# A change to a kernel

A Trainium2 kernel in Tile. Each change is traced through the code before it is run; then its result is given, and at the end why.

## The inputs

From the reference program:

~~~python
D_MODEL = 1024
BATCH = 1
SEQ = 2048
DEPTH = 1
CTX_LEN = 256
GRID_W = 64
EPS = 1e-6
NEG_INF = -1e30
GDN_HEADS = 4
GDN_DK = 128
GDN_DV = 128
GDN_QKV = GDN_HEADS * (2 * GDN_DK + GDN_DV)
GDN_WIDTH = GDN_HEADS * GDN_DV
SHORT_CONV = 5
CHUNK = 64
ATT_HEADS = 8
ATT_KV_HEADS = 2
ATT_GROUP = ATT_HEADS // ATT_KV_HEADS
ATT_HD = 64
ATT_WIDTH = ATT_HEADS * ATT_HD
ATT_KV_WIDTH = ATT_KV_HEADS * ATT_HD
WINDOW = 128
ATT_BLOCK = 128
ROPE_BASE = 10000.0
AXIS_DIM = ATT_HD // 2
STATE_SIZES = (GDN_QKV, 2 * GDN_HEADS, 2 * GDN_HEADS, ATT_KV_WIDTH, ATT_KV_WIDTH)
REST_SIZES = (GDN_WIDTH, ATT_WIDTH, ATT_WIDTH, D_MODEL, D_MODEL)
N_STATE = GDN_QKV + 4 * GDN_HEADS + 2 * ATT_KV_WIDTH
N_IN = N_STATE + GDN_WIDTH + 2 * ATT_WIDTH + 2 * D_MODEL
kernel_name = 'hybrid_gdn_swa_prefix_dit'
_drawn_inputs = setup_inputs
def setup_inputs(seed: int = 0) -> dict:
    key = jax.random.key(seed)
    ks = jax.random.split(key, 18)
    f32 = jnp.float32
    def nrm(k, shape, s):
        return jax.random.normal(k, shape, f32) * s
    x = nrm(ks[0], (BATCH, SEQ, D_MODEL), 1.0)
    c = nrm(ks[1], (BATCH, D_MODEL), 1.0)
    ctx = nrm(ks[2], (BATCH, CTX_LEN, D_MODEL), 1.0)
    c_ctx = nrm(ks[3], (D_MODEL,), 1.0)
    norm_w = 1.0 + nrm(ks[4], (DEPTH, D_MODEL), 0.02)
    w_mod = nrm(ks[5], (DEPTH, D_MODEL, 3 * D_MODEL), 0.5 * D_MODEL ** -0.5)
    b_mod = nrm(ks[6], (DEPTH, 3 * D_MODEL), 0.01)
    w_in = nrm(ks[7], (DEPTH, D_MODEL, N_IN), D_MODEL ** -0.5)
    conv_w = nrm(ks[8], (DEPTH, SHORT_CONV, GDN_QKV), SHORT_CONV ** -0.5)
    a_log = jnp.log(jax.random.uniform(ks[9], (DEPTH, 2, GDN_HEADS), f32, 1.0, 16.0))
    dt = jnp.exp(jax.random.uniform(ks[10], (DEPTH, 2, GDN_HEADS), f32, math.log(1e-3), math.log(1e-1)))
    dt_bias = dt + jnp.log(-jnp.expm1(-dt))
    gdn_norm_w = 1.0 + nrm(ks[11], (DEPTH, GDN_DV), 0.02)
    q_norm_w = 1.0 + nrm(ks[12], (DEPTH, ATT_HD), 0.02)
    k_norm_w = 1.0 + nrm(ks[13], (DEPTH, ATT_HD), 0.02)
    sink = nrm(ks[14], (DEPTH, ATT_HEADS), 0.5)
    w_proj_a = nrm(ks[15], (DEPTH, GDN_WIDTH, D_MODEL), GDN_WIDTH ** -0.5)
    w_proj_b = nrm(ks[16], (DEPTH, ATT_WIDTH, D_MODEL), ATT_WIDTH ** -0.5)
    w_out = nrm(ks[17], (DEPTH, D_MODEL, D_MODEL), D_MODEL ** -0.5)
    return {'x': x, 'c': c, 'ctx': ctx, 'c_ctx': c_ctx, 'norm_w': norm_w, 'w_mod': w_mod,
            'b_mod': b_mod, 'w_in': w_in, 'conv_w': conv_w, 'a_log': a_log, 'dt_bias': dt_bias,
            'gdn_norm_w': gdn_norm_w, 'q_norm_w': q_norm_w, 'k_norm_w': k_norm_w, 'sink': sink,
            'w_proj_a': w_proj_a, 'w_proj_b': w_proj_b, 'w_out': w_out}
def setup_inputs(seed=0):
    import zlib
    import numpy as np
    out = dict(_drawn_inputs(seed))
    spreads = {}
    factors = {'ctx': 7.737,
     'c_ctx': 3.769,
     'norm_w': 8.0,
     'b_mod': 8.0,
     'a_log': 3.843,
     'gdn_norm_w': 8.0,
     'q_norm_w': 8.0,
     'k_norm_w': 8.0,
     'sink': 8.0}
    for name, (base, spread) in spreads.items():
        noise = np.random.default_rng([zlib.crc32(name.encode()), seed]).standard_normal(out[name].shape)
        drawn = base * np.exp(spread * noise) if base else spread * noise
        out[name] = jnp.asarray(drawn.astype(out[name].dtype))
    for name, factor in factors.items():
        out[name] = (out[name] * factor).astype(out[name].dtype)
    return out
~~~

## The kernel

This version passes the check below. Parts that the changes do not touch are left out, as marked.

~~~python
from contextlib import ExitStack, nullcontext
import numpy as np
import concourse.bass as bass
import concourse.tile as tile
from concourse import mybir
F32 = mybir.dt.float32
F32R = mybir.dt.float32r
BF16 = mybir.dt.bfloat16
AF = mybir.ActivationFunctionType
ALU = mybir.AluOpType
AX = mybir.AxisListType
PSUM = bass.MemoryType.PSUM
DRAM = bass.MemoryType.DRAM
L, LC, D = 2048, 256, 1024
KT = D // 128
NB, NCB = L // 128, LC // 128
NC = NB + NCB
H = 4
EPS = 1e-6
C_ST, C_QB = 1536, 2320
C_ZA, C_ZB, C_GA, C_GB = 1808, 2832, 3344, 4368
NST = 272
VB, SB, KB = 1, 1, 1
def f32(ap):
    return ap.bitcast(F32)
def hybrid(tc, ins, out, dbg=None, upto=9):
    nc = tc.nc
    V, S, G, T = nc.vector, nc.scalar, nc.gpsimd, nc.tensor
    ctx = ExitStack()
    with ctx:
        _hybrid(ctx, tc, nc, V, S, G, T, ins, out, dbg, upto)
def _hybrid(ctx, tc, nc, V, S, G, T, ins, out, dbg, upto):
    dma = nc.sync.dma_start
    adma = nc.scalar.dma_start
    dram = ctx.enter_context(tc.tile_pool(name="dram", bufs=1, space=DRAM))
    cst = ctx.enter_context(tc.tile_pool(name="cst", bufs=1))
    pers = ctx.enter_context(tc.tile_pool(name="pers", bufs=1))
    def dscr(name, shape, dt=F32):
        return dram.tile(shape, dt, name=name)
    def mem(tag):
        if dbg is not None:
            print("MEM", tag, tile.free_sbuf_bytes_per_partition(tc))
    def dump(name, t):
        if dbg is not None and name in dbg:
            dma(dbg[name], t)
    ident = cst.tile([128, 128], F32, name="ident")
    dma(ident, ins["k_mats"][0])
    identr = cst.tile([128, 128], F32R, name="identr")
    V.tensor_copy(identr, ident)
    w_in = ins["w_in"][0]
    expo = cst.tile([128, 2], F32, name="expo")
    V.memset(expo[:, 0:1], -0.5)
    V.memset(expo[:, 1:2], 0.5)
    def rsq(o, x, j=0):
        G.tensor_tensor(o, x, expo[:, j:j + 1].to_broadcast(list(x.shape)), op=ALU.pow)
    modA = pers.tile([128, KT, 2], F32, name="modA")
    modB = pers.tile([128, KT, 2], F32, name="modB")
    silc = pers.tile([128, KT, 2], F32, name="silc")
    bg = pers.tile([128, NC, 16], F32, name="bg")
    al = pers.tile([128, 8], F32, name="al")
    dtb = pers.tile([128, 8], F32, name="dtb")
    rstd = pers.tile([128, NC], F32, name="rstd")
    beta = pers.tile([128, NC, 8], F32, name="beta")
    g = pers.tile([128, NC, 8], F32, name="g")
    ghi = pers.tile([128, NC, 8], F32R, name="ghi")
    glo = pers.tile([128, NC, 8], F32R, name="glo")
# ... lines 67 to 88 left out
    ysp = many("ysp", 4, [128, KT, 512])
# ... lines 90 to 92 left out
    def hpool(name, groups):
        p = tc.tile_pool(name=name, bufs=1, side="right", reuse_waits="tile")
        hpools.append(p)
        p_ = p.__enter__()
        for gi in groups:
            n = LC if gi == 4 else 512
            hh[gi] = p_.tile([128, KT, n], F32R, name=f"hh{gi}", tag=f"hh{gi}")
            hl[gi] = p_.tile([128, KT, n], F32R, name=f"hl{gi}", tag=f"hl{gi}")
        return p_
# ... lines 102 to 105 left out
    def psum_phase(side, **banks):
        if pst[side]:
            pst[side][0].__exit__(None, None, None)
            pst[side] = None
        if banks:
            pst["n"] += 1
            pool = tc.tile_pool(name=f"ps{pst['n']}", bufs=1, space=PSUM, side=side, reuse_waits="tile")
            pst[side] = (pool, pool.__enter__(), banks)
            for tag, n in banks.items():
                pst[side][1].tile([128, 1024 if tag == "sc" else 512], F32, name=f"{tag}_", tag=tag, bufs=n)
    def psum(tag, shape, dt=F32, name=None):
        _, p, banks = pst["left" if tag in pst["left"][2] else "right"]
        return p.tile(shape, dt, name=name or tag, tag=tag, bufs=banks[tag])
    def acc(shape, dt=F32, name="acc"):
        return psum("acc", shape, dt, name)
    psum_phase("left", acc=3)
    psum_phase("right", hps=4, kt=1)
    def hsrc(c):
        if c < NCB:
            return hh[4][:, :, c * 128:c * 128 + 128], hl[4][:, :, c * 128:c * 128 + 128]
        b = c - NCB
        o = (b % 4) * 128
        return hh[b // 4][:, :, o:o + 128], hl[b // 4][:, :, o:o + 128]
    def scalars1():
# ... lines 130 to 133 left out
        V.tensor_scalar(beta, beta, 1.0, None, op0=ALU.add)
        V.reciprocal(beta, beta)
        buf = py.tile([128, 516], F32, name="spb", tag="y", bufs=4)
# ... lines 137 to 140 left out
        V.tensor_scalar(d, e, 2.0, None, op0=ALU.add)
        V.reciprocal(d, d)
        V.tensor_tensor(e, e, d, op=ALU.mult)
        V.tensor_tensor(d, e, e, op=ALU.mult)
        p = py.tile([128, 512], F32, name="spp", tag="cacc")[:, 0:144].rearrange("p (c n) -> p c n", n=8)
# ... lines 146 to 149 left out
        V.tensor_tensor(p, p, e, op=ALU.mult)
        V.tensor_scalar(xx, xx, 0.0, None, op0=ALU.max)
        V.scalar_tensor_tensor(p, p, 2.0, xx, op0=ALU.mult, op1=ALU.add)
        V.tensor_tensor(g, p, al.unsqueeze(1).to_broadcast(sh), op=ALU.mult)
        V.tensor_copy(ghi, g)
        V.tensor_tensor(glo, g, f32(ghi), op=ALU.subtract)
    def decays(pool, matr, c, le, ge):
        dps = psum("gps", [128, H, 128], name="dps")
        n = 0
        for d, m in ((0, le), (1, ge)):
            for gx in (ghi, glo):
                gm = (pool.tile([128, H, 128], F32R, name="gm", bufs=2) if n < 2 else pb.tile([128, H, 128], F32R, name="gm", tag="dtl", bufs=1) if n == 2 else pb.tile([128, H, 128], F32R, name="gm", tag="st"))
# ... lines 162 to 169 left out
        dt = pb.tile([128, H, 128], F32, name="dt", tag="o")
        S.activation(dt, dps, AF.Exp)
        adma(Dsp[c], dt)
    def mod_gate(pool, ones):
        for n in range(2):
            cs_ = slice(2 * D + n * 512, 2 * D + n * 512 + 512)
            gacc = pool.tile([128, 512], F32, name="gacc", bufs=1)
            for k in range(KT):
                wm = pool.tile([128, 512], F32, name="wmg", bufs=2)
# ... lines 179 to 186 left out
            grow = ev.tile([1, 512], F32, name="grow", tag="rt")
# ... lines 188 to 192 left out
    def weights(src, kt, by_act=False):
        wh = wq.tile([128, KT, 128], F32R, name="wh")
        wl = wq.tile([128, KT, 128], F32R, name="wl")
        for k in range(0, kt, 4):
            wr = wq.tile([128, 4, 128], F32, name="wr", bufs=2)
            dma(wr, src[k * 128:(k + 4) * 128].rearrange("(k p) c -> p k c", p=128))
            if by_act:
                S.copy(wh[:, k:k + 4], wr)
            else:
                G.tensor_scalar(wh[:, k:k + 4], wr, 1.0, 1.0, op0=ALU.mult, op1=ALU.mult)
            V.tensor_tensor(wl[:, k:k + 4], wr, f32(wh[:, k:k + 4]), op=ALU.subtract)
        return wh, wl
    ORDER = [8, 9, 10, 11, 4, 5, 6, 7]
    if True:
        px_ = tc.tile_pool(name="p0x", bufs=4, reuse_waits="tile")
        px = px_.__enter__()
        pm_ = tc.tile_pool(name="p0m", bufs=1, side="right", reuse_waits="tile")
        pm = pm_.__enter__()
        rows = pm.tile([40, 128], F32, name="rows")
# ... lines 212 to 216 left out
        craw = pm.tile([128, 40], F32, name="craw")
# ... lines 218 to 220 left out
        ct = pm.tile([128, KT, 2], F32, name="ct")
        S.activation(ct, cc_, AF.Tanh, scale=0.5)
        V.scalar_tensor_tensor(ct, ct, 1.0, cc_, op0=ALU.add, op1=ALU.mult)
        V.tensor_scalar(silc, ct, 0.5, None, op0=ALU.mult)
        sil4 = pm.tile([128, KT, 4], F32R, name="sil4")
        V.tensor_copy(sil4[:, :, 0:2], silc)
        V.tensor_tensor(sil4[:, :, 2:4], silc, f32(sil4[:, :, 0:2]), op=ALU.subtract)
        sel = pm.tile([4, 2], F32, name="sel")
        V.tensor_tensor(sel, ident[0:4, 0:2], ident[0:4, 2:4], op=ALU.add)
        def load_x(c):
            xt = px.tile([128, D], F32, name="xt")
            src = ins["ctx"][0, c * 128:(c + 1) * 128] if c < NCB else ins["x"][0, (c - NCB) * 128:(c - NCB + 1) * 128]
            dma(xt, src)
            return xt
        def norm_x(c, xt):
            ss = px.tile([128, 2], F32, name="ss")
            for j in range(2):
                junk = px.tile([128, 512], BF16, name="junk", bufs=1)
# ... lines 239 to 241 left out
                else:
                    junk2 = px.tile([128, 512], BF16, name="junk2", bufs=1)
# ... lines 244 to 248 left out
        modT = pm.tile([128, 16, 2], F32, name="modT")
        for j in range(2):
            mps = [psum("acc" if n == 0 else "hps", [4, 512], name=f"mps{n}") for n in range(2)]
            for k in range(KT):
                wm = pm.tile([128, D], F32, name="wm", bufs=7)
                wm_dma = dma(wm, ins["w_mod"][0, k * 128:(k + 1) * 128, j * D:j * D + D])
                wmh = pm.tile([128, D], F32R, name="wmh", bufs=2)
                wml = pm.tile([128, D], F32R, name="wml", bufs=2)
# ... lines 257 to 266 left out
            mrow = pm.tile([4, D], F32, name="mrow", tag="wm", bufs=7)
# ... lines 268 to 278 left out
        def make_h(xts, hi, lo, cc):
            n = len(xts) * 128
            for k in range(0, KT, 2):
                h32 = px.tile([128, 2, 256], F32, name="h32", bufs=2)
                for i in range(2):
                    ps = psum("hps", [128, 512])
                    for j, xt in enumerate(xts):
                        T.transpose(ps[:, j * 128:(j + 1) * 128], xt[:, (k + i) * 128:(k + i + 1) * 128], ident)
                    S.activation(h32[:, i, :n], ps[:, :n], AF.Identity, scale=modA[:, k + i, cc:cc + 1],
                                 bias=modB[:, k + i, cc:cc + 1])
                G.tensor_scalar(hi[:, k:k + 2], h32[:, :, :n], 1.0, 1.0, op0=ALU.mult, op1=ALU.mult)
                V.tensor_tensor(lo[:, k:k + 2], h32[:, :, :n], f32(hi[:, k:k + 2]), op=ALU.subtract)
# ... lines 291 to 293 left out
        pa_ = tc.tile_pool(name="p1a", bufs=2, side="right", reuse_waits="tile")
        pa = pa_.__enter__()
        pw_ = tc.tile_pool(name="p1w", bufs=1, side="right", reuse_waits="tile")
        pw = pw_.__enter__()
        make_h(pre, hh[4], hl[4], 1)
        def tm_weights(col, n):
            wh = pw.tile([128, KT, NST], F32R, name="wh", tag="wh")
            wl = pw.tile([128, KT, NST], F32R, name="wl", tag="wl")
            for k in range(KT):
                wr = pw.tile([128, NST], F32, name="wr", tag="wr", bufs=3)
                dma(wr[:, :n], w_in[k * 128:(k + 1) * 128, col:col + n])
                S.copy(wh[:, k, :n], wr[:, :n])
                V.tensor_tensor(wl[:, k, :n], wr[:, :n], f32(wh[:, k, :n]), op=ALU.subtract)
            return wh[:, :, :n], wl[:, :, :n]
        def tm_dense(c, wh, wl, n):
            ps = acc([128, 512], name="tmps")
            xh, xl = hsrc(c)
            for k in range(KT):
                T.matmul(ps[:, :n], lhsT=xh[:, k], rhs=wh[:, k], start=k == 0, stop=False)
                T.matmul(ps[:, :n], lhsT=xl[:, k], rhs=wh[:, k], start=False, stop=False)
                T.matmul(ps[:, :n], lhsT=xh[:, k], rhs=wl[:, k], start=False, stop=k == KT - 1)
            return ps[:, :n]
# ... lines 316 to 320 left out
        def norm_w(pool, nm):
            wn = pool.tile([128, 2, 64], F32, name="wn", bufs=1)
            with tc.issue_after(wm_dma.ins):
                dma(wn[:, 0], ins[nm].to_broadcast([128, 64]))
            x, y = (wn[:, j].rearrange("p (a h f) -> p a h f", a=2, h=2) for j in range(2))
            G.tensor_copy(y[:, :, 0], x[:, :, 1])
            G.tensor_copy(y[:, :, 1], x[:, :, 0])
            return wn
        wn = norm_w(pa, "k_norm_w")
        def qk_norm_rope(pool, bufs, ps, nh, c, wn):
            ps = ps.rearrange("p (h d) -> p h d", d=64)
            sq = pool.tile([128, 4, 64], F32, name="sq", tag="sq", bufs=bufs)
            S.activation(sq[:, :nh], ps, AF.Square)
            ss = pool.tile([128, 4], F32, name="ssn", bufs=bufs)
# ... lines 335 to 337 left out
            xn = pool.tile([128, 4, 64], F32, name="xn", bufs=bufs)[:, :nh]
# ... lines 339 to 343 left out
            cw = pool.tile([128, 2, 64], F32, name="cw", bufs=bufs)
# ... lines 345 to 347 left out
            t2 = pool.tile([128, 4, 64], F32, name="t2", tag="sq", bufs=bufs)[:, :nh]
# ... lines 349 to 356 left out
        def state_pair(c, pss):
            vst = pa.tile([128, 2, 2, 2, 64], F32R, name="vst", bufs=VB)
            sq = pa.tile([128, 4, 64], F32, name="sq", bufs=SB)
# ... lines 360 to 366 left out
            ss = pa.tile([128, 4], F32, name="ssn")
# ... lines 368 to 370 left out
            xn = pa.tile([128, 4, 64], F32, name="xn", bufs=SB)
# ... lines 372 to 377 left out
            else:
                cw = pa.tile([128, 2, 2, 64], F32, name="cw")
# ... lines 380 to 382 left out
                t2 = pa.tile([128, 4, 64], F32, name="t2", tag="sq", bufs=SB)
# ... lines 384 to 392 left out
            kh = pa.tile([128, 4, 2, 2, 64], F32R, name="kh", bufs=KB)
# ... lines 394 to 396 left out
            ks = pa.tile([128, 2, 2, 2, 128], F32, name="ks", bufs=KB)
# ... lines 398 to 405 left out
        def q_block(pool, c, hv, ps, wn):
            y = qk_norm_rope(pool, 2, ps, 4, c, wn)
            qh = pb.tile([128, 4, 2, 64], F32R, name="qh", tag="st")
            S.copy(qh[:, :, 0], y)
            V.tensor_tensor(qh[:, :, 1], y, f32(qh[:, :, 0]), op=ALU.subtract)
            kt = psum("zt", [128, 4, 128], F32R)
            for h in range(4):
                T.transpose(kt[:, h], qh[:, h].rearrange("p x d -> p (x d)"), identr)
            qs = pb.tile([128, 4, 128], F32, name="qs", tag="o")
            S.copy(qs, f32(kt))
            adma(Qsp[c - NCB, :, hv * 4:hv * 4 + 4], qs)
        mem("p1a")
        state_pair(0, [tm_dense(c, wh, wl, NST) for c in range(NCB)])
        for gi in range(8):
# ... lines 420 to 427 left out
            if gi == 7:
                px_.__exit__(None, None, None)
                wq_ = tc.tile_pool(name="wts", bufs=2, reuse_waits="tile")
# ... lines 431 to 437 left out
    pers2_ = tc.tile_pool(name="pers2", bufs=1)
    pers2 = pers2_.__enter__()
    mats = pers2.tile([128, 5, 128], F32, name="mats")
    dma(mats, ins["k_mats"][1:6].rearrange("m p c -> p m c"))
    le, ge, gt, lt, ones = (mats[:, j] for j in range(5))
    br = pers2.tile([128, NC, 8], F32, name="br")
    brs = pers2.tile([128, NC, 8], F32, name="brs")
    npre = pers2.tile([128, NC, 8], F32, name="npre")
    suf = pers2.tile([128, NC, 8], F32, name="suf")
    tot = pers2.tile([128, NC, 8], F32, name="tot")
    ssk = pers2.tile([128, NC, H], F32, name="ssk")
    rk2 = pers2.tile([128, NC, H], F32, name="rk2")
    rin = pers2.tile([128, NC, H], F32, name="rin")
    alpha = pers2.tile([128, NB, H], F32, name="alpha")
    cw = pers2.tile([128, 12, 5], F32, name="cw")
    def fm_dense(ps, w, xh, xl, kt=KT):
        wh, wl = w
        for k in range(kt):
            T.matmul(ps, lhsT=wh[:, k], rhs=xh[:, k], start=k == 0, stop=False)
            T.matmul(ps, lhsT=wh[:, k], rhs=xl[:, k], start=False, stop=False)
            T.matmul(ps, lhsT=wl[:, k], rhs=xh[:, k], start=False, stop=k == kt - 1)
    def scalars2(pool):
# ... lines 460 to 468 left out
        V.tensor_tensor(brs, br, suf, op=ALU.mult)
        for j in range(2):
            ps = psum("zt", [72, 128])
            T.transpose(ps, br[:, j * 9:j * 9 + 9].rearrange("p c d -> p (c d)"), ident)
            bt = pool.tile([72, 128], F32, name="bt", tag="st")
# ... lines 474 to 476 left out
    ev_ = tc.tile_pool(name="ev", bufs=2, reuse_waits="tile")
    ev = ev_.__enter__()
    py_ = tc.tile_pool(name="p1y", bufs=2, reuse_waits="tile")
    py = py_.__enter__()
    pb_ = tc.tile_pool(name="p1b", bufs=2, reuse_waits="tile")
# ... lines 482 to 485 left out
    def conv(y, m, n):
        a = py.tile([128, 512], F32, name="cacc")[:, :n]
        S.activation(a, y[:, 0:n], AF.Copy, scale=cw[:, m, 0:1])
        for t in range(1, 5):
            V.scalar_tensor_tensor(a, y[:, t:t + n], cw[:, m, t:t + 1], a, op0=ALU.mult, op1=ALU.add)
        S.activation(y[:, 0:n], a, AF.Tanh, scale=0.5)
        last_conv[0] = V.scalar_tensor_tensor(a, y[:, 0:n], 1.0, a, op0=ALU.add, op1=ALU.mult)
        return a
    def decay_of(h, c0, nn):
        dt = pb.tile([128, 4, 128], F32, name="dtl", bufs=1)[:, :nn]
        dma(dt, Dsp[c0:c0 + nn, :, h].rearrange("c p i -> p c i"))
        return dt
    def spill_blocks(d, t, c0, nn, h):
        for b in range(2):
            r = slice(b * 64, b * 64 + 64)
            dma(Nsp[d][c0:c0 + nn, h, b].rearrange("c r i -> r c i"), t[r, :, r])
        dma(offsp[d][c0:c0 + nn, :, h].rearrange("c r i -> r c i"), t[64:128, :, 0:64])
    def finish(m, z, c0, n):
# ... lines 504 to 508 left out
        if m < 4:
            dma(qTsp[h, :, b0 * 128:b0 * 128 + n], z)
            kT = pb.tile([128, 4, 128], F32, name="kTl", tag="st")
# ... lines 512 to 514 left out
        ps = psum("zt", [128, 4, 128])
        for j in range(nn):
            T.transpose(ps[:, j], zc[j], ident)
        if m < 8:
            dt = decay_of(h, c0, nn)
            for j in range(nn):
                junk = pb.tile([128, 128], BF16, name="junk", bufs=1)
# ... lines 522 to 526 left out
            p = pb.tile([128, 4, 128], F32, name="p", tag="o")[:, :nn]
# ... lines 528 to 532 left out
        if m >= 4:
            st = pb.tile([128, 4, 128], F32, name="st")[:, :nn]
            S.copy(st, ps[:, :nn])
            spill((ksp if m < 8 else vsp)[c0:c0 + nn, :, h], st)
        if 4 <= m < 8:
# ... lines 538 to 540 left out
            pt = pb.tile([128, 4, 128], F32, name="pt", tag="o")[:, :nn]
            S.copy(pt, pps[:, :nn])
            spill_blocks(0, pt, c0, nn, h)
    def qkv(order, after, w=None, beside=()):
        w = w or weights(w_in[:, order[0] * 128:order[0] * 128 + 128], KT)
        beside = iter(beside)
        for mi, m in enumerate(order):
# ... lines 548 to 550 left out
            for si, (xh, xl, c0, n) in enumerate(segs):
                ps = acc([128, 512], name="lps")[:, :n]
                fm_dense(ps, w, xh, xl)
                y = py.tile([128, 516], F32, name="y", bufs=4)
# ... lines 555 to 587 left out
    dc_ = tc.tile_pool(name="decay", bufs=1, side="right", reuse_waits="tile")
    dc = dc_.__enter__()
    def all_decays():
        matr = ev.tile([128, 4, 128], F32R, name="matr", tag="rt")[:, 0:2]
        V.tensor_copy(matr, mats[:, 2:4])
        scalars1()
        for c in range(NC):
            decays(dc, matr, c, le, ge)
            yield
# ... lines 597 to 601 left out
    def q_pass(pool):
        wn = norm_w(pool, "q_norm_w")
        for hv in range(2):
            wh = pool.tile([128, KT, 256], F32R, name="qwh", bufs=1)
            wl = pool.tile([128, KT, 256], F32R, name="qwl", bufs=1)
            col = C_QB + hv * 256
            for k in range(0, KT, 2):
                wr = wq.tile([128, 2, 256], F32, name="wrq", tag="wr")
# ... lines 610 to 616 left out
    with tc.tile_pool(name="q_pass", bufs=2, side="right", reuse_waits="tile") as pq:
        jobs = q_pass(pq)
        qkv([0, 1, 2, 3], None, None, jobs)
        for _ in jobs:
            pass
    bs_ = tc.tile_pool(name="base", bufs=1, side="right", reuse_waits="tile")
    bs = bs_.__enter__()
    def runs(chunks):
        out = []
        for i, c in enumerate(chunks):
            if out and c == out[-1][1] + out[-1][2]:
                out[-1][2] += 1
            else:
                out.append([i, c, 1])
        return out
    def base(si, npool, pool, fr, bk):
        n = 8 * len(fr)
        h1 = max(32, n)
        N = npool.tile([128, 64, 64], F32, name="N")
        nb = npool.tile([128, 64], F32, name="nb")
# ... lines 637 to 644 left out
        for q in range(4):
# ... lines 646 to 648 left out
            V.tensor_tensor(N[h1:h1 + n, r, 0:w], N[h1:h1 + n, r, 0:w],
                            nb[h1:h1 + n, r].unsqueeze(2).to_broadcast([n, 16, w]), op=ALU.mult)
        yield 9
        A = N[0:h1 + n]
        for m in range(1, 63):
            tmp = pool.tile([128, 1376], F32, name="btmp")
# ... lines 655 to 658 left out
            V.tensor_tensor(A[:, m + 1:, 0:m], A[:, m + 1:, 0:m], tv, op=ALU.add)
            yield 2 * (65 + 1.04 * r * m) / 1e3
        for q in range(4):
            r, w = slice(q * 16, q * 16 + 16), 64 - q * 16
# ... lines 663 to 665 left out
        for d, chunks in ((0, fr), (1, bk)):
            p0 = d * h1
            dma(Xset[d][si].rearrange("c h b r j -> (c h b) (r j)"), N[p0:p0 + n].rearrange("p r j -> p (r j)"))
            for ci, c in enumerate(chunks):
                Xsp[d][c] = Xset[d][si][ci]
        yield 1
    def base4(fr, bk):
        N = bs2.tile([128, 64, 64], F32, name="N")
        nb = bs2.tile([128, 64], F32, name="nb")
        buf = bs2.tile([128, 1376], F32, name="btmp")
        X = buf[:, 0:1024].rearrange("p (r s) -> p r s", s=16)
# ... lines 677 to 684 left out
        for q in range(4):
            G.memset(X[q * 32:q * 32 + 32].rearrange("p r s -> p (r s)")[:, 16 * q:16 * q + 976:65], 1.0)
        yield
        for q in range(4):
            r, w = slice(q * 16, q * 16 + 16), q * 16 + 16
            V.tensor_tensor(N[0:32, r, 0:w], N[0:32, r, 0:w], nc_[:, 0:w].unsqueeze(1).to_broadcast([32, 16, w]), op=ALU.mult)
            V.tensor_tensor(N[0:32, r, 0:w], N[0:32, r, 0:w], nb[0:32, r].unsqueeze(2).to_broadcast([32, 16, w]), op=ALU.mult)
        for q in range(1, 4):
            dma(N[q * 32:q * 32 + 32], N[0:32])
        yield
        for m in range(63):
            r, n = 63 - m, m // 4 + 1
# ... lines 697 to 700 left out
            if m % 6 == 5:
                yield
        for d, chunks in ((0, fr), (1, bk)):
            for ci, c in enumerate(chunks):
                for q in range(4):
                    p0 = q * 32 + d * 16 + ci * 8
                    dma(X4sp[d, ci, q], X[p0:p0 + 8])
        yield
    def rest(ev, m, by_act):
        col, dst, mm = ((C_ZA, zasp, m) if m < 4 else (C_ZB, zbsp, m - 4) if m < 8 else
                        (C_GA, gasp, m - 8) if m < 16 else (C_GB, gbsp, m - 16))
        w = weights(w_in[:, col + mm * 128:col + mm * 128 + 128], KT, by_act)
        return w, dst, mm
    def rest_run(ev, job, m, gi):
        w, dst, mm = job
        ps = acc([128, 512], name="rps")
        fm_dense(ps, w, hh[gi], hl[gi])
        t = ev.tile([128, 512], F32, name="rt", bufs=2)
        S.activation(t, ps, AF.Tanh, scale=0.5)
        if m < 8:
            V.scalar_tensor_tensor(t, t, 1.0, ps, op0=ALU.add, op1=ALU.mult)
        (dma if m < 8 else adma)(dst[gi][mm], t)
    BESIDE = 15
    PACE = -1
    NWO = 5
    LAT = lambda *cs: [NCB + c for c in cs]
# ... lines 727 to 730 left out
    def gates(ms, gis, beside=(), by_act=False):
        beside = iter(beside)
        job = rest(ev, ms[0], by_act)
        for i, m in enumerate(ms):
            for j, gi in enumerate(gis):
                rest_run(ev, job, m, gi)
                if j == 0:
                    nxt = rest(ev, ms[i + 1], by_act) if i + 1 < len(ms) else None
                    next(beside, None)
            job = nxt
    bs2_ = tc.tile_pool(name="base2", bufs=1, reuse_waits="tile")
    bs2 = bs2_.__enter__()
    with tc.tile_pool(name="gate", bufs=1, reuse_waits="tile") as gp:
        gates(list(range(24)), (2, 3), mod_gate(gp, ones), by_act=True)
    LAST = (LAT(14, 15), LAT(0, 1))
# ... lines 746 to 750 left out
    last_base = base4(*LAST)
    next(last_base)
    mem("r1a")
    bs_.__exit__(None, None, None)
# ... lines 755 to 757 left out
    def paced(i):
        return tc.issue_after(units_done[i]) if 0 <= i < len(units_done) else nullcontext()
    def att_consts(pool):
        kc = pool.tile([128, 2, 2, LC], F32R, name="kc")
        for h in range(2):
            dma(f32(kc[:, h]), Ksp[h, :, :, 0:LC].rearrange("x p t -> p x t"))
        vc = pool.tile([128, NCB, 2, 128], F32R, name="vc")
        dma(f32(vc), Vsp[0:NCB].rearrange("c p h x -> p c h x"))
        band = pool.tile([128, 9, 128], F32, name="band", bufs=1)
# ... lines 767 to 770 left out
        sk = pool.tile([128, 2, 8], F32, name="sk")
# ... lines 772 to 774 left out
    def attention(pool, big, blocks, cc):
        kc, vc, sk, band = cc
        def queries(n):
            lo_b, hi_b = max(n - 1, 0), min(n + 1, NB - 1)
            nw_ = hi_b - lo_b + 1
            W = nw_ * 128
            t0 = (NCB + lo_b) * 128
            qT = pool.tile([128, 8, 128], F32R, name="qT")
            dma(f32(qT), Qsp[n])
            kw = big.tile([128, 2, 2, 384], F32R, name="kw")
            for h in range(2):
                dma(f32(kw[:, h, :, :W]), Ksp[h, :, :, t0:t0 + W].rearrange("x p t -> p x t"))
            vw = pool.tile([128, 3, 2, 128], F32R, name="vw", bufs=2)
            dma(f32(vw[:, :nw_]), Vsp[NCB + lo_b:NCB + hi_b + 1].rearrange("c p h x -> p c h x"))
            return kw, vw, qT, nw_
        def scores(n, kv, qq):
            kw, vw, qT, nw_ = qq
            W = nw_ * 128
            p = big.tile([128, 4, 640], F32, name="pr", bufs=3)
            sm = pool.tile([128, 4, 4], F32, name="sm", bufs=3)
# ... lines 795 to 808 left out
            es = pool.tile([128, 4], F32, name="es")
# ... lines 810 to 817 left out
        def weighted(n, kv, qq, p):
            kw, vw, qT, nw_ = qq
            szb = pool.tile([64, 4, 128], F32, name="szb", bufs=1)
# ... lines 821 to 825 left out
            for kb in range(nk):
# ... lines 827 to 829 left out
                ph = big.tile([128, 4, 128], F32R, name="ph")
                S.copy(ph, pt)
                pl = pool.tile([128, 4, 128], F32R, name="pl")
# ... lines 833 to 835 left out
                last = T.matmul(av, lhsT=v, rhs=pl, start=False, stop=kb == nk - 1)
            units_done.append(last.ins)
            t = pool.tile([64, 4, 128], F32, name="avt", bufs=1)
            S.copy(t, av[64:128])
# ... lines 840 to 844 left out
        def start(i):
            n, kv = units[i]
            if n not in qs:
                qs[n] = queries(n)
            pr[i] = scores(n, kv, qs[n])
        AHEAD = 2
# ... lines 851 to 856 left out
    def in_step(products):
        first = None
        for h in range(H):
            for p in products:
                with tc.issue_after(first.ins) if first else nullcontext():
                    i = p(h)
                first = i
    def merge(pool, cs):
        hs = range(H)
        Xs, offs, tp = [], [], []
        for d, c in enumerate(cs):
            X = pool.tile([128, H, 128], F32, name=f"mx{d}", bufs=2)
            G.memset(X, 0.0)
            if c in LAST[d]:
                x4 = pool.tile([128, 4, H, 16], F32, name="x4")
# ... lines 872 to 880 left out
            off = pool.tile([128, H, 64], F32, name=f"moff{d}", bufs=2)
            dma(off[64:128], offsp[d][c])
            Xs.append(X)
            offs.append(off)
        for d in range(2):
            tps = psum(f"mg{d}", [128, H, 128], name="mtp")
            for h in hs:
                if d == 0:
                    T.transpose(tps[:, h], Xs[0][:, h], ident)
                else:
                    T.transpose(tps[:, h, 64:128], Xs[1][64:128, h], ident[64:128, 64:128])
            tp.append(tps)
        brb = [br[:, c, d * 4:d * 4 + 4].unsqueeze(2).to_broadcast([128, H, 64]) for d, c in enumerate(cs)]
        y0, y1 = offs[0], pool.tile([128, H, 64], F32, name="my1")
        W, X = pool.tile([128, H, 128], F32, name="mw", bufs=2), Xs[1]
# ... lines 896 to 912 left out
    def scan_consts(pool):
        gw = pool.tile([128, 1], F32, name="gw")
        dma(gw, ins["gdn_norm_w"][0].rearrange("(p o) -> p o", o=1))
        V.tensor_scalar(gw, gw, 0.5, None, op0=ALU.mult)
        al2 = pool.tile([128, NB, H], F32, name="al2")
        V.tensor_tensor(al2, alpha, alpha, op=ALU.mult)
        V.tensor_scalar(al2, al2, 1.0 / 128, None, op0=ALU.mult)
        return gw, al2
    def finalize(pool, b, o, cs, d):
        gw, al2 = cs
        ss = pool.tile([128, H], F32, name="fss", bufs=2)
        for h in range(H):
            junk = pool.tile([128, 128], BF16, name="fjunk")
# ... lines 926 to 930 left out
        V.tensor_tensor(o, o, ss.unsqueeze(2).to_broadcast([128, H, 128]), op=ALU.mult)
        sza = pool.tile([128, H, 128], F32, name="sza", bufs=2)
        dma(sza, zasp[b // 4][:, :, b % 4 * 128:b % 4 * 128 + 128].rearrange("h p t -> p h t"))
        def rest():
            ps = psum(f"mg{1 - d}", [128, H, 128], name="fps")
            for h in range(H):
                T.transpose(ps[:, h], o[:, h], ident)
            V.scalar_tensor_tensor(sza, ps, gw, sza, op0=ALU.mult, op1=ALU.mult)
            dma(yasp[b // 4][:, :, b % 4 * 128:b % 4 * 128 + 128].rearrange("h p t -> p h t"), sza)
        return rest
    def scan(pool, pool2, cs, after):
        state = [None, None]
        orders = ([0, 1] + LAT(*range(NB)), [1, 0] + LAT(*range(NB - 1, -1, -1)))
        seen = set()
        late = []
        last_S = [None]
        def bc(t, d, c):
            return t[:, c, d * 4:d * 4 + 4].unsqueeze(2).to_broadcast([128, H, 128])
        def chain(d, st, W):
            c = orders[d][st]
            last = st == NC - 1
            k4 = pool.tile([128, H, 128], F32, name=f"k4{d}", bufs=2)
            if not last:
                dma(k4, ksp[c])
            x = pool.tile([128, H, 128], F32, name=f"x{d}", bufs=2)
# ... lines 956 to 958 left out
            if S0 is not None:
                kT4 = pool.tile([128, H, 128], F32, name=f"kT{d}")
# ... lines 961 to 970 left out
            if not last:
                v3 = pool.tile([128, H, 128], F32, name=f"v3{d}")
                V.tensor_tensor(v3, vps, bc(brs, d, c), op=ALU.mult)
            v2 = None
            if c >= NCB:
                v2 = pool.tile([128, H, 128], F32, name=f"v2{d}", bufs=2)
                for h in range(H):
                    S.activation(v2[:, h], vps[:, h], AF.Copy, scale=br[:, c, d * 4 + h:d * 4 + h + 1])
            if not last:
# ... lines 980 to 982 left out
                S1 = pool.tile([128, H, 128], F32, name=f"S{d}", bufs=2)
# ... lines 984 to 992 left out
        def output(d, st, S0, v2):
            c = orders[d][st]
            b = c - NCB
            qT4 = pool2.tile([128, H, 128], F32, name=f"qT{d}", bufs=2)
            dma(qT4, qTsp[:, :, b * 128:(b + 1) * 128].rearrange("h p t -> p h t"))
            qd = pool2.tile([128, H, 128], F32, name=f"qd{d}", bufs=2)
# ... lines 999 to 1005 left out
            oa = pool2.tile([128, H, 128], F32, name=f"oa{d}", bufs=2)
# ... lines 1007 to 1017 left out
            if b in seen:
                late.append((b, oa, d))
            else:
                dma(osp[b], oa.rearrange("p h d -> p (h d)"))
                seen.add(b)
        W = merge(pool, [orders[d][0] for d in range(2)])
        for st in range(NC):
            r = [chain(d, st, W[d]) for d in range(2)]
            ready = [finalize(pool2, b, oa, cs, d) for b, oa, d in late]
            late.clear()
            if st + 1 < NC:
                W = merge(pool, [orders[d][st + 1] for d in range(2)])
# ... lines 1030 to 1034 left out
            if 2 <= st < NC - 2:
                with tc.high_priority(-after), tc.issue_after(last_S[0].ins):
                    next(last_base, None)
        for b, oa, d in late:
            finalize(pool2, b, oa, cs, d)()
    with tc.tile_pool(name="scan", bufs=1, side="right", reuse_waits="tile") as scp:
        scl_ = tc.tile_pool(name="scan2", bufs=1, reuse_waits="tile")
        scl = scl_.__enter__()
        cs = scan_consts(scl)
        gates(list(range(4)), (1, 0))
        first = tc.cur_priority
        with tc.high_priority(first):
            scan(scp, scl, cs, first)
        gates(list(range(4, BESIDE)), (1, 0))
        mem("r1b")
        scl_.__exit__(None, None, None)
    bs2_.__exit__(None, None, None)
    def proj_w():
        wp.extend([hA.tile([128, 4, D], F32R, name=f"wp{x}", tag=f"h{x}{a}") for x in "hl"] for a in range(2))
        for j in range(2):
            cs_ = slice(j * 512, j * 512 + 512)
            for a, nm in enumerate(("w_proj_a", "w_proj_b")):
                wh, wl = wp[a]
                for k in range(4):
                    wr = wq.tile([128, 512], F32, name="wpr", tag="wr", bufs=2)
                    dma(wr, ins[nm][0, k * 128:k * 128 + 128, cs_])
                    S.copy(wh[:, k, cs_], wr)
                    G.tensor_tensor(wl[:, k, cs_], wr, f32(wh[:, k, cs_]), op=ALU.subtract)
            yield
    def load_y(pool, gi):
        yy = []
        for src, po, tags in ((yasp, wq, ("wh", "wl")), (ybsp, pool, ("ybh", "ybl"))):
            hs, ls = [], []
            for k in range(4):
                if k % 2 == 0:
                    yh = po.tile([128, 2, 512], F32R, name="yh", tag=tags[0])
                    yl = po.tile([128, 2, 512], F32R, name="yl", tag=tags[1])
                yr = wq.tile([128, 512], F32, name="yr", tag="wr", bufs=2)
                dma(yr, src[gi][k])
                last["yh", k] = S.copy(yh[:, k % 2], yr)
                last["yl", k] = V.tensor_tensor(yl[:, k % 2], yr, f32(yh[:, k % 2]), op=ALU.subtract)
                hs.append(yh[:, k % 2])
                ls.append(yl[:, k % 2])
            yy.append((hs, ls))
        return yy
    def project(pool, wp, gi, yy=None, first=-99):
        yy = yy or load_y(pool, gi)
        for m in range(KT):
            i = first + m
            us = []
            ms = slice(m * 128, m * 128 + 128)
            for j, tsp in enumerate((gasp, gbsp)):
                ps = acc([128, 512], name="pps")
                (wh, wl), (hs, ls) = wp[j], yy[j]
                with paced(i):
                    for k in range(4):
                        T.matmul(ps, lhsT=wh[:, k, ms], rhs=hs[k], start=k == 0, stop=False)
                        T.matmul(ps, lhsT=wh[:, k, ms], rhs=ls[k], start=False, stop=False)
                        T.matmul(ps, lhsT=wl[:, k, ms], rhs=hs[k], start=False, stop=k == 3)
                if j == 0:
                    t = ev.tile([128, 512], F32, name="ta", tag="rt", bufs=2)
                else:
                    t = pool.tile([128, 512], F32, name="tb")
                dma(t, tsp[gi][m])
                V.scalar_tensor_tensor(t, t, 1.0, ps, op0=ALU.add, op1=ALU.mult)
                us.append(t)
            (V if gi == 3 else G).tensor_tensor(us[0], us[0], us[1], op=ALU.add)
            dma(ysp[gi][:, m], us[0])
    psum_phase("left")
    psum_phase("right")
    psum_phase("left", acc=1)
    psum_phase("right", sc=2, pt=2, av=1)
    al_ = tc.tile_pool(name="attl", bufs=2, reuse_waits="tile")
    al = al_.__enter__()
    ar_ = tc.tile_pool(name="attr", bufs=2, side="right", reuse_waits="tile")
    ar = ar_.__enter__()
    attention(al, ar, [4 * gi + j for gi in (1, 2, 0, 3) for j in range(4)], att_consts(al))
    gates(list(range(BESIDE, 24)), (1, 0))
    wp, last = [], {}
    halves = proj_w()
    with tc.tile_pool(name="proj", bufs=2, reuse_waits="tile") as pj:
        next(halves)
        yy = load_y(pj, 1)
        next(halves)
        for j, gi in enumerate((1, 2, 0)):
            project(pj, wp, gi, yy, 8 * j + 8 + PACE)
            yy = None
        mem("r2")
        psum_phase("right")
        psum_phase("left")
        psum_phase("left", acc=8)
        p_last = tc.cur_priority
        project(pj, wp, 3)
    ar_.__exit__(None, None, None)
    al_.__exit__(None, None, None)
    EN = mybir.EngineType
    hpools.pop().__exit__(None, None, None)
    with tc.tile_pool(name="p4h", bufs=1, side="right", reuse_waits="tile") as hr, \
            tc.tile_pool(name="p4e", bufs=1, side="right", reuse_waits="tile") as er, \
            tc.tile_pool(name="p4l", bufs=1, reuse_waits="tile") as el, \
            tc.tile_pool(name="p4", bufs=1, reuse_waits="tile") as p4:
        units = [(gi, j * 256) for gi in (1, 2, 0, 3) for j in range(2)]
        OPS = {"P1": ("A11", "B11"), "P2": ("A12", "B21"), "P3": ("S4", "B22"), "P7": ("S3", "T3"),
               "P6": ("S2", "T2"), "P5": ("S1", "T1"), "P4": ("A22", "T4")}
        seq = [(u, nm) for nm in OPS for u in range(2)] + [(u, nm) for u in range(2, 8) for nm in OPS]
        NP = 6
        BH = lambda pool, nm: pool.tile([128, 4, 512], F32R, name=nm)
        home = {"B11": er, "B21": er, "B22": el, "B12": el}
        B = {nm: po.tile([128, 4, 512], F32, name=nm, tag=nm) for nm, po in home.items()}
# ... lines 1144 to 1146 left out
        A, Y = {}, {}
        def load_w(nm):
            i, j = int(nm[1]) - 1, int(nm[2]) - 1
            adma(B[nm], ins["w_out"][0, i * 512:i * 512 + 512, j * 512:j * 512 + 512].rearrange("(k p) c -> p k c", p=128))
        def load_quad(u, nm):
            gi, o = units[u]
            if nm == "A2":
                t = p4.tile([128, 8, 128], F32, name="yA2", tag=f"yA2{u % 2}")
                adma(t, ysp[gi][:, :, o + 128:o + 256])
                Y[u, "A21"], Y[u, "A22"] = t[:, 0:4], t[:, 4:8]
                return
            c = int(nm[2]) - 1
            po = {(0, "A11"): el, (0, "A12"): er, (1, "A11"): er}.get((u % 2, nm), p4)
            Y[u, nm] = po.tile([128, 4, 128], F32, name=f"y{nm}", tag=f"y{nm}{u % 2}")
            adma(Y[u, nm], ysp[gi][:, c * 4:c * 4 + 4, o:o + 128])
        def split_lo(nm, eng, src=None, place=None):
            if place:
                lo[nm] = home[place].tile([128, 4, 512], F32R, name=nm + "l", tag=place)
            eng.tensor_tensor(lo[nm], B[src or nm], f32(hi[nm]), op=ALU.subtract)
        def pair(k):
            j = k % NP
            A[k] = [(el, er, hr)[min(j, 2)].tile([128, 4, 128], F32R, name=f"a{x}", tag=f"a{j}{x}") for x in "hl"]
        def his(k):
            if k not in A:
                pair(k)
            u, nm = seq[k]
            S.copy(A[k][0], Y[u, OPS[nm][0]])
        def los(k):
            u, nm = seq[k]
            (G if nm == "P4" else V).tensor_tensor(A[k][1], Y[u, OPS[nm][0]], f32(A[k][0]), op=ALU.subtract)
# ... lines 1177 to 1200 left out
        for nm in ("B22", "T3"):
            lo[nm] = BH(hr, nm + "l")
        for nm in ("T2", "T1", "T4"):
            hi[nm] = BH(hr, nm + "h")
        def s3(u, eng):
            eng.tensor_tensor(Y[u, "A21"], Y[u, "A11"], Y[u, "A21"], op=ALU.subtract)
            Y[u, "S3"] = Y[u, "A21"]
        def s2(u, eng):
            Y[u, "S2"] = wq.tile([128, 4, 128], F32, name="s2", tag="wr", bufs=2)
            eng.tensor_tensor(Y[u, "S2"], Y[u, "A22"], Y[u, "S3"], op=ALU.subtract)
        def s4(u):
            V.tensor_tensor(Y[u, "A12"], Y[u, "A12"], Y[u, "S2"], op=ALU.subtract)
            Y[u, "S4"] = Y[u, "A12"]
        def s1(u, eng):
            eng.tensor_tensor(Y[u, "A11"], Y[u, "S2"], Y[u, "A11"], op=ALU.add)
            Y[u, "S1"] = Y[u, "A11"]
        R, held, early = {}, {}, {}
        outs = [(u, q) for u, nm in seq for q in {"P2": ["00"], "P5": ["11", "01"], "P4": ["10"]}.get(nm, [])]
        X = {}
        def load_x(j):
            if j < len(outs):
                u, q = outs[j]
                gi, o = units[u]
                r, c = int(q[0]), int(q[1])
                rows = slice(gi * 512 + o + r * 128, gi * 512 + o + r * 128 + 128)
                xr = p4.tile([128, 512], F32, name="xr", bufs=4)
                dma(xr, ins["x"][0, rows, c * 512:c * 512 + 512])
                X[u, q] = xr, out[0, rows, c * 512:c * 512 + 512], gbc[:, c * 512:c * 512 + 512], j
        def store(u, q, t, eng):
            xr, dst, gate, j = X.pop((u, q))
            eng.tensor_tensor(t, t, gate, op=ALU.mult)
            (V if u == 7 else G).tensor_tensor(xr, t, xr, op=ALU.add)
            dma(dst, xr)
            load_x(j + 4)
        def outputs(k):
# ... lines 1236 to 1238 left out
            if nm == "P1":
                held[u] = wq.tile([128, 2, 512], F32, name="hold", tag="wh")
                S.copy(held[u][:, 0], ps)
            elif nm == "P2":
                og = ev.tile([128, 512], F32, name="og", tag="rt")
# ... lines 1244 to 1246 left out
                else:
                    store(u, "00", og, gp)
            elif nm == "P6":
                V.tensor_tensor(held[u][:, 0], ps, held[u][:, 0], op=ALU.add)
                V.tensor_tensor(held[u][:, 1], R[u, "P7"], held[u][:, 0], op=ALU.add)
            elif nm == "P5":
                h2 = wq.tile([128, 2, 512], F32, name="hold2", tag="wl")
# ... lines 1254 to 1258 left out
                if u == 7:
                    xr, dst, gate, _ = X[u, "10"]
                    V.tensor_tensor(held[u][:, 1], held[u][:, 1], gate, op=ALU.mult)
                    V.tensor_tensor(xr, xr, held[u][:, 1], op=ALU.add)
            elif nm == "P4" and u == 7:
                xr, dst, gate, _ = X[u, "10"]
                V.tensor_tensor(held[u][:, 0], ps, gate, op=ALU.mult)
                V.tensor_tensor(xr, held[u][:, 0], xr, op=ALU.add)
                dma(dst, xr)
            elif nm == "P4":
                V.tensor_tensor(held[u][:, 1], ps, held[u][:, 1], op=ALU.add)
                store(u, "10", held[u][:, 1], gp)
        def product(k):
            u, nm = seq[k]
            b = OPS[nm][1]
            ps = R[u, nm] = acc([128, 512], name=nm)
            (h, l), wh, wl = A[k], hi[b], lo[b]
            for j in range(4):
                T.matmul(ps, lhsT=h[:, j], rhs=wh[:, j], start=j == 0, stop=False)
                T.matmul(ps, lhsT=h[:, j], rhs=wl[:, j], start=False, stop=False)
                T.matmul(ps, lhsT=l[:, j], rhs=wh[:, j], start=False, stop=j == 3)
        with tc.manual_schedule(engines={EN.DVE, EN.Activation, EN.Pool, EN.PE}):
            split_lo("B21", V)
# ... lines 1282 to 1284 left out
            gbc = p4.tile([128, D], F32, name="gbc")
# ... lines 1286 to 1289 left out
            his(3)
# ... lines 1291 to 1296 left out
            for k in range(len(seq) + 1):
                u, i = divmod(k, 7)
                if i == 0 and 2 <= u < 7:
                    for nm in ("A11", "A12", "A2"):
                        load_quad(u + 1, nm)
                if k + 4 < len(seq):
                    los(k + 4)
                if k == 0:
                    S.copy(hi["T2"], B["B11"])
                    s3(1, V)
                    s2(1, V)
                    s4(1)
                elif k == 1:
                    split_lo("T3", V, "B12")
                elif k == 3:
                    split_lo("T2", V, "B11", "B12")
                    V.tensor_tensor(B["B22"], B["B22"], B["B11"], op=ALU.subtract)
                elif k == 4:
                    S.copy(hi["T1"], B["B22"])
                    s1(0, V)
                    s1(1, V)
                    V.tensor_tensor(B["B21"], B["B21"], B["B11"], op=ALU.subtract)
                elif k == 5:
                    S.copy(hi["T4"], B["B21"])
                    split_lo("T1", V, "B22", "B11")
                elif k == 7:
                    split_lo("T4", V, "B21", "B22")
                    load_quad(2, "A11")
                    load_quad(2, "A12")
                elif k == 9:
                    load_quad(2, "A2")
                    for u in range(2):
                        store(u, "00", *early[u])
                elif k == 11:
                    s3(2, V)
                    s2(2, V)
                    s4(2)
                    s1(2, G)
                if k + 6 < len(seq):
                    u, nm = seq[k + 6]
                    if u > 2 and nm == "P2":
                        s3(u, G)
                        s2(u, V)
                    elif u > 2 and nm == "P7":
# ... lines 1341 to 1351 left out
    wq_.__exit__(None, None, None)
    psum_phase("left")
def constants():
    i = np.arange(128)
# ... lines 1356 to 1360 left out
    cols = np.tile(np.arange(64, dtype=np.float32), L // 64)
# ... lines 1362 to 1368 left out
_INS = ["x", "c", "ctx", "c_ctx", "norm_w", "w_mod", "b_mod", "w_in", "conv_w", "a_log", "dt_bias",
        "gdn_norm_w", "q_norm_w", "k_norm_w", "sink", "w_proj_a", "w_proj_b", "w_out"]
def kernel(**inputs):
# ... lines 1372 to 1377 left out
    for n, a in host.items():
        arrays[f"in_{n}_dram"] = a
        aps[n] = nc.dram_tensor(f"in_{n}_dram", a.shape, mybir.dt.from_np(a.dtype), kind="ExternalInput").ap()
    o = nc.dram_tensor("out_0_dram", (1, L, D), F32, kind="ExternalOutput").ap()
# ... lines 1382 to 1386 left out
~~~

## The check

Each version is built for the chip and then run in the instruction-level simulator with its race detector on. The run must end, and the outputs must be finite and agree with the reference within bounds. A version can fail by a data race, a semaphore race, a deadlock, NaN or inf, wrong values, a read of memory that it has not written, or a refusal by the build. The simulator fills memory that was never written with NaN and refuses most reads of bytes that still belong to an earlier tile. Tile gives a tile its slot at its first write; tiles of one tag take their slots in the order in which the code first writes them, while other ready work may be reordered; a deadlock over slots is found when the kernel is built.

## Change 1, to the kernel above

~~~diff
--- before.py
+++ after.py
@@ -1077,8 +1077,9 @@
                 ls.append(yl[:, k % 2])
             yy.append((hs, ls))
         return yy
-    def project(pool, wp, gi, yy=None, first=-99):
+    def project(pool, wp, gi, yy=None, first=-99, late=()):
         yy = yy or load_y(pool, gi)
+        left = []
         for m in range(KT):
             i = first + m
             us = []
@@ -1091,6 +1092,9 @@
                         T.matmul(ps, lhsT=wh[:, k, ms], rhs=hs[k], start=k == 0, stop=False)
                         T.matmul(ps, lhsT=wh[:, k, ms], rhs=ls[k], start=False, stop=False)
                         T.matmul(ps, lhsT=wl[:, k, ms], rhs=hs[k], start=False, stop=k == 3)
+                if m in late:
+                    us.append((ps, tsp))
+                    continue
                 if j == 0:
                     t = ev.tile([128, 512], F32, name="ta", tag="rt", bufs=2)
                 else:
@@ -1098,8 +1102,25 @@
                 dma(t, tsp[gi][m])
                 V.scalar_tensor_tensor(t, t, 1.0, ps, op0=ALU.add, op1=ALU.mult)
                 us.append(t)
+            if m in late:
+                left.append(late_sum(gi, m, us))
+                continue
             (V if gi == 3 else G).tensor_tensor(us[0], us[0], us[1], op=ALU.add)
             dma(ysp[gi][:, m], us[0])
+        return left
+    def late_sum(gi, m, us):
+        def run():
+            ts = [pool.tile([128, 512], F32, name=nm, tag=tag, bufs=2)
+                  for pool, nm, tag in ((ev, "ta", "rt"), (wq, "tb", "wr"))]
+            for t, (_, tsp) in zip(ts, us):
+                dma(t, tsp[gi][m])
+            yield
+            for t, (ps, _) in zip(ts, us):
+                V.scalar_tensor_tensor(t, t, 1.0, ps, op0=ALU.add, op1=ALU.mult)
+            V.tensor_tensor(ts[0], ts[0], ts[1], op=ALU.add)
+            dma(ysp[gi][:, m], ts[0])
+            yield
+        return run()
     psum_phase("left")
     psum_phase("right")
     psum_phase("left", acc=1)
@@ -1124,7 +1145,7 @@
         psum_phase("left")
         psum_phase("left", acc=8)
         p_last = tc.cur_priority
-        project(pj, wp, 3)
+        sums67 = project(pj, wp, 3, late=(6, 7))
     ar_.__exit__(None, None, None)
     al_.__exit__(None, None, None)
     EN = mybir.EngineType
@@ -1278,6 +1299,8 @@
                 T.matmul(ps, lhsT=h[:, j], rhs=wl[:, j], start=False, stop=False)
                 T.matmul(ps, lhsT=l[:, j], rhs=wh[:, j], start=False, stop=j == 3)
         with tc.manual_schedule(engines={EN.DVE, EN.Activation, EN.Pool, EN.PE}):
+            for j in sums67:
+                next(j)
             split_lo("B21", V)
             his(2)
             for q in ((0, "A2"), (1, "A12"), (1, "A2")):
@@ -1287,6 +1310,7 @@
             for j in range(4):
                 load_x(j)
             los(2)
+            next(sums67[0])
             his(3)
             los(3)
             split_lo("B22", V)
@@ -1307,6 +1331,7 @@
                     s2(1, V)
                     s4(1)
                 elif k == 1:
+                    next(sums67[1])
                     split_lo("T3", V, "B12")
                 elif k == 3:
                     split_lo("T2", V, "B11", "B12")
@@ -1336,8 +1361,8 @@
                     u, nm = seq[k + 6]
                     if u > 2 and nm == "P2":
                         s3(u, G)
+                    elif u > 2 and nm == "P7":
                         s2(u, V)
-                    elif u > 2 and nm == "P7":
                         s4(u)
                         s1(u, G)
                 if k + 5 < len(seq):
~~~

### Trace

1. Hunks in order.
- H1: `project` gains `late=()` and `left`; no buffers.
- H2: for `m in late` the `acc` tile `ps` is kept; no gate load, no evacuation.
- H3: `late_sum` is a generator: tiles `ta` (pool `ev`, tag `rt`, bufs 2) and `tb` (pool `wq`, tag `wr`, bufs 2), two loads, a yield, two PSUM reads, an add, a store to `ysp[gi][:, m]`.
- H4: `project(pj, wp, 3, late=(6, 7))`; four `acc` tiles stay live.
- H5: first halves of both generators at the head of `manual_schedule`.
- H6: second half for m=6 after `los(2)`.
- H7: second half for m=7 at k=1.
- H8: `s2(u, V)` for u>2 moves from the "P2" branch to the "P7" branch; tag `wr`.

2. H1 to H4, run for gi=3. Trips m=0..5 take acc tiles 0..11 and evacuate them as before. Trip m=6 takes tiles 12, 13 and m=7 takes 14, 15, each with its group ended by `stop=k == 3`. The closure binds `gi`, `m`, `us` per call, and `us = []` is new on each trip. `us` holds (ps, gasp), (ps, gbsp), matching `ta`, `tb`. The arithmetic (t+1)·ps and the sum equal the original. VectorE reads one PSUM tensor input per instruction, which is legal. The three earlier calls have `late=()` and ignore the returned list.

3. Do the four held banks starve `acc=8`? Four banks stay free, and `psum_phase("left")` closes only at the end. The m=6 reads are issued on VectorE before the k loop and the m=7 reads at k=1. Products 0..3 fit in the free banks. `R[u, "P7"]` is held until P6, which comes at k≥6. So the banks alone do not form a cycle, provided the m=6 and m=7 reads can run.

4. Tag `rt`, two slots. H5 writes `ta6` and `ta7`, one slot each. The earlier holders are `ta` of m=4 and `ta` of m=5, each released by its add and store. `ta6` is released by the store at H6, `ta7` at k=1. The next `rt` tile printed is `og` in `outputs` for "P2". `seq` starts (0,P1),(1,P1),(0,P2),(1,P2), so `og` comes at k≥2, after both releases in program order. The two `og` tiles are kept until k=9, as before. No wait on `rt` points backwards.

5. Tag `wr`, two slots, in order of first write. H5 writes `tb6` and `tb7` by DMA; both slots are taken if no earlier tile of the tag is live. `tb6` is released by `V.tensor_tensor(ts[0], ts[0], ts[1], op=ALU.add)` at H6. `tb7` is released at k=1. `s2(1, V)` at k=0 writes a `wr` tile on VectorE, after H6 and before H7, so it needs the slot of `tb6`. That is free only if nothing else took it.

6. Where is `Y[0, "S2"]`? The printed loop has `s1(0, V)` at k=4, which reads `Y[0, "S2"]`, and `los(k + 4)` at k=0 reads `Y[0, "S4"]` (seq[4] = (0,P3)), which `s4(0)` forms from `Y[0, "S2"]`. The loop holds no `s2(0, …)`: k=0 handles u=1, k=11 u=2, the tail u>2. `los(k + 4)` stands above the `if k == 0` block. So `s2(0)` and `s4(0)` must run before the loop in the passing code. The diff context prints the head of the manual block: `split_lo("B21", V)`, `his(2)`, the `load_quad` loop, `gbc`, `load_x`, `los(2)`, `his(3)`, `los(3)`, `split_lo("B22", V)`; no `s2` there. The remaining places are lines 1177 to 1200, which precede the definition of `s2`, and lines 1293 to 1296. A call before the `def` is impossible, so `s2(0)` stands in 1293 to 1296 (left out), after H6.

7. Lifetime of `Y[0, "S2"]`. It is written just before the loop and takes the slot `tb6` gave up. Its readers after `s4(0)` are `s1(0, V)` at k=4 and the pair for (0,P6): seq[8], with `los(8)` at k=4 and `his(8)` near it. So it holds its slot until k=4 at least. After `s4(1)`, `Y[1, "S2"]` is read by `s1(1, V)` at k=4 and the pair for (1,P6), with `los(9)` at k=5. In the passing code these two tiles fill both slots from k=0 to k=5, consistent with `bufs=2`.

8. Slots after the change, by hand:
- H5: slot a = `tb6`, slot b = `tb7`.
- H6: a is released.
- before the loop: a = `Y[0, "S2"]`, held to k=4.
- k=0: `s2(1, V)` needs a slot. a is released by VectorE reads at k=4; b by the VectorE add at k=1 (`next(sums67[1])`).
Both releases are VectorE instructions written after `s2(1, V)`. The block is under `tc.manual_schedule(engines={EN.DVE, …})`, which by its name holds these engines to the written order. The Trainium skill ("PSUM — Partial Sum Buffer") states that the VectorE queue is strict FIFO. The write of `Y[1, "S2"]` therefore stands at the head of the queue, waiting for a release that sits behind it. Three `wr` tiles are live at k=0 against two slots.

9. Could `tb7` take its slot later? Tiles of one tag are first written in code order, so the load of `tb7` precedes both `s2` writes. The DMA is on the sync queue, which is outside the manual set, but deferring it would only hold back `Y[0, "S2"]` and `Y[1, "S2"]` as well. The m=7 half needs only `ta7`, `tb7` and two finished banks, so a free reordering of VectorE would dissolve the cycle; the manual schedule is what forbids it. How that construct treats a slot wait is not checked here.

10. H8. For u=3, seq index of P2 is 14+7+1 = 22, so `s3(3, G)` runs at k=16; P7 is index 24, so `s2`, `s4`, `s1` run at k=18. `S4` is needed by P3, index 23: `los(23)` at k=19, and the `his` under `if k + 5 < len(seq)` at k=18, printed after the branch. `S2` is needed at index 25, `los` at k=21. For u=7 the indices are 50 and 52, k=44 and 46. `s2` precedes `s4` and `s1` in the branch and follows `s3`, so values are unchanged and the `wr` lifetime is shorter.

11. Reads of `ysp[3]`. `units[6]`, `units[7]` use gi=3, loaded by `load_quad(u + 1, nm)` at k=35 and k=42, long after the stores at H6 and k=1. All eight m slices are written by then. Space does not grow: 2 KiB tiles go into tags that already hold `[128, 512]` fp32.

12. Weighing. Values, operands, banks and DRAM order hold. The one fault is the slot count on tag `wr` at k=0: `tb7` and `Y[0, "S2"]` hold both slots while `s2(1, V)` needs a third, and both releases lie later in the fixed VectorE order. The place of `s2(0)` is deduced from printed readers, and the fixed order from the `manual_schedule` line. The forecast is a deadlock over slots, reported when the kernel is built.

Verdict before the run: it deadlocks (chance of passing: 17 in 100).

### Result

The version deadlocked.

~~~text
DeadlockException: Deadlock detected!
Tile xr_19746 (needed by I-19747, InstDMACopy from kernel.py::1248) is waiting for a slot of tag 'xr' (without tag= or offset=, a tile's tag is its name) of pool 'p4' (bufs=4); all of that tag's slots are held by xr_19534, xr_19536, xr_19538, xr_19540.
Tile s2_19558 (needed by I-19559, InstTensorTensor from kernel.py::1231) is waiting for a slot of tag 'wr' of pool 'wts' (bufs=2); all of that tag's slots are held by s2_19551, tb_19521.
If the tiles on a line above must be live at the same time, raise bufs= for their tag or give some of them another tag.
  line 1407, in kernel: with tile.TileContext(nc, schedule_with_timeline_sim=True) as tc:
~~~

## Trying a fix

Step 8 found this fault: on tag `wr`, `s2_19551` is u=0's tile and `tb_19521` is the m=7 gate; `s2_19558` is u=1's. The `xr_19746` line is likely downstream. The m=7 half must precede `s2(1, V)`; heading k=0 delays it most safely.

~~~diff
--- before.py
+++ after.py
@@ -1327,4 +1327,5 @@
                     los(k + 4)
                 if k == 0:
+                    next(sums67[1])
                     S.copy(hi["T2"], B["B11"])
                     s3(1, V)
@@ -1332,5 +1333,4 @@
                     s4(1)
                 elif k == 1:
-                    next(sums67[1])
                     split_lo("T3", V, "B12")
                 elif k == 3:
~~~

The add of m=7 now frees its `wr` slot before `s2(1, V)` asks for one, so at most two tiles of the tag are live. Its inputs, two loaded gates and two finished banks, depend on nothing later in the VectorE order. `ta` leaves `rt` earlier too, well before `og`. No space is added. The remaining risk is a second fault in left-out lines or among the held banks that the deadlock hid; it looks small. Chance of passing: 88 in 100.

The patched version passed the check.

The run confirms that the m=7 half fits at the head of k=0 and that no second fault lay behind the deadlock; it tests neither H8 nor the held banks alone, and the patched version was not run on a chip. The patch cures the fault and gives up only the m=7 half's place at k=1. "delays it most safely" is too strong: directly above `s2(1, V)`, or beside `next(sums67[0])`, would also serve by the same count, though neither was run. "must precede" is too strong as well: the message names a larger `bufs=` or another tag as other ways out.

## Why change 1 failed

The rule comes from the message: a tile waits for a slot while all slots of its tag are held. It becomes a deadlock when no release of one of those slots can run before the waiting write. Here every such release was written after that write on VectorE, whose order the block fixes.

In the original kernel `tb` came from `pool` under its own tag, so the first two `s2` tiles had the two `wr` slots to themselves.

On a chip. The build stops while the instructions are being ordered, so no program exists and nothing reaches a chip.

The trace in hindsight. Step 8 decided it. Step 7 has one false span: "fill both slots from k=0 to k=5". By the printed readers both are held to k=4, and only `Y[1, "S2"]` to k=5. Step 6 deduced `s2(0)` from left-out lines; the message's order of the `tb` and `s2` tiles supports it. Its list of remaining places missed lines 1284 and 1286, which are not printed either; the message numbers `s2_19551` after the first four `xr` tiles, and the `load_x` loop that makes them stands below both lines. Step 4 (`og` kept to k=9) and steps 7 and 10 (the place of `his`) also rested on left-out lines. The result settles step 9's doubt: the manual block does not reorder round the wait. Its claim about free reordering was not run. The patched version keeps H8 and the held banks and passes, agreeing with steps 3 and 10.

To carry over. When deferred work inside a `manual_schedule` block borrows an existing pool tag, count the live tiles of that tag at each first write against `bufs`. Where all slots are held, check that at least one release can run without the instruction that needs the slot; on one engine of fixed order, that release must be written first.
